# A change to a kernel

A Trainium2 kernel in Tile. Each change is traced through the code before it is run; then its result is given, and at the end why.

## The inputs

From the reference program:

~~~python
D_MODEL = 1024
BATCH = 1
SEQ = 2048
DEPTH = 1
HEAD_DIM = 64
N_HEADS = D_MODEL // HEAD_DIM
N_SB_HEADS = N_HEADS // 2
N_CA_HEADS = N_HEADS - N_SB_HEADS
D_SB = N_SB_HEADS * HEAD_DIM
D_CA = N_CA_HEADS * HEAD_DIM
D_IN = 3 * D_SB + 3 * D_CA
D_FF = 4 * D_MODEL
CHUNK = 64
LEFT_CHUNKS = 8
BAND = (LEFT_CHUNKS + 1) * CHUNK
REL_CLIP = 128
N_REL = 2 * REL_CLIP + 1
Q_BLOCK = 128
EPS = 1e-6
NEG_INF = -1e30
kernel_name = "hybrid_stickbreak_chunkrel_adaln_encoder"
_drawn_inputs = setup_inputs
def setup_inputs(seed: int = 0) -> dict:
    key = jax.random.key(seed)
    ks = jax.random.split(key, 16)
    f32 = jnp.float32
    x = jax.random.normal(ks[0], (BATCH, SEQ, D_MODEL), f32)
    c = jax.random.normal(ks[1], (BATCH, D_MODEL), f32)
    g_norm1 = 1.0 + 0.01 * jax.random.normal(ks[2], (DEPTH, D_MODEL), f32)
    w_in = jax.random.normal(ks[3], (DEPTH, D_MODEL, D_IN), f32) * D_MODEL ** -0.5
    g_q = 1.0 + 0.01 * jax.random.normal(ks[4], (DEPTH, HEAD_DIM), f32)
    g_k = 1.0 + 0.01 * jax.random.normal(ks[5], (DEPTH, HEAD_DIM), f32)
    rel_bias = 0.1 * jax.random.normal(ks[6], (DEPTH, N_CA_HEADS, N_REL), f32)
    w_o = jax.random.normal(ks[7], (DEPTH, D_MODEL, D_MODEL), f32) * D_MODEL ** -0.5
    g_norm2 = 1.0 + 0.01 * jax.random.normal(ks[8], (DEPTH, D_MODEL), f32)
    w1 = jax.random.normal(ks[9], (DEPTH, D_MODEL, D_FF), f32) * D_MODEL ** -0.5
    w2 = jax.random.normal(ks[10], (DEPTH, D_FF, D_MODEL), f32) * D_FF ** -0.5
    w_ada = jax.random.normal(ks[11], (DEPTH, D_MODEL, 6 * D_MODEL), f32) * (0.5 * D_MODEL ** -0.5)
    b_ada = 0.01 * jax.random.normal(ks[12], (DEPTH, 6 * D_MODEL), f32)
    return {"x": x, "c": c, "g_norm1": g_norm1, "w_in": w_in, "g_q": g_q, "g_k": g_k,
            "rel_bias": rel_bias, "w_o": w_o, "g_norm2": g_norm2, "w1": w1, "w2": w2,
            "w_ada": w_ada, "b_ada": b_ada}
def setup_inputs(seed=0):
    import zlib
    import numpy as np
    out = dict(_drawn_inputs(seed))
    spreads = {}
    factors = {'g_norm1': 8.0, 'g_q': 8.0, 'g_k': 8.0, 'rel_bias': 8.0, 'g_norm2': 8.0, 'b_ada': 3.443}
    for name, (base, spread) in spreads.items():
        noise = np.random.default_rng([zlib.crc32(name.encode()), seed]).standard_normal(out[name].shape)
        drawn = base * np.exp(spread * noise) if base else spread * noise
        out[name] = __import__('jax').numpy.asarray(drawn.astype(out[name].dtype))
    for name, factor in factors.items():
        out[name] = (out[name] * factor).astype(out[name].dtype)
    return out
~~~

## The kernel

This version passes the check below. Parts that the changes do not touch are left out, as marked.

~~~python
from contextlib import ExitStack
from itertools import product
import concourse.bass as bass
import concourse.tile as tile
from concourse import mybir
from concourse.masks import make_identity
from concourse._compat import with_exitstack
F32 = mybir.dt.float32
F32R = mybir.dt.float32r
BF16 = mybir.dt.bfloat16
AF = mybir.ActivationFunctionType
ALU = mybir.AluOpType
AX = mybir.AxisListType
PSUM = bass.MemoryType.PSUM
DRAM = bass.MemoryType.DRAM
P = 128
# ... lines 17 to 22 left out
TB = 512
NTB = S // TB
CW = 256
# ... lines 26 to 33 left out
class Banks:
    def __init__(self, *homes):
        self.homes = list(homes)
    def tile(self, shape, dtype, tag, name):
        pl, tag, bufs = self.homes.pop(0)
        self.homes.append((pl, tag, bufs))
        return pl.tile(shape, dtype, tag=tag, name=name, bufs=bufs)
class Later:
    def __init__(self):
        self.jobs = []
    def add(self, ticks, job):
        self.jobs.append([ticks, job])
# ... lines 46 to 52 left out
    def flush(self):
        while self.jobs:
            self.jobs.pop(0)[1]()
@with_exitstack
def encoder_kernel(ctx, tc, xT, c, g1, g2, w_in, w_rest, gqk, bias, w_o, w1, w2, w_ada, b_ada, out):
    nc = tc.nc
# ... lines 59 to 65 stand in the diff
    rows = {}
    ring = ctx.enter_context(tc.tile_pool(name="ring", bufs=3))
    padr = ctx.enter_context(tc.tile_pool(name="padr", bufs=1, side="right"))
    padr.tile([P, 56], F32, tag="pad", name="padr")
    pz = ctx.enter_context(tc.tile_pool(name="pz", bufs=4, space=PSUM))
    zb, db = (pz, "z", 4), (pz, "ps", 2)
# ... lines 72 to 75 left out
        return {i: dram.tile(shape, F32, name=name + "_".join(map(str, i))) for i in product(*map(range, counts))}
# ... lines 77 to 84 left out
    scr_b = scratch("scr_b", [P, WIN], NH)
# ... lines 86 to 102 left out
    small = {t: [cols[:, 8 * (4 * i + j) : 8 * (4 * i + j) + 1] for j in range(4)] for i, t in enumerate(("m0", "m1", "l", "r"))}
    def column(tag):
        small[tag].append(small[tag].pop(0))
# ... lines 106 to 129 left out
        pv = pp.tile([P, TB], F32, tag="ps", name=f"pv{tg}")
# ... lines 131 to 152 left out
        pr = pp.tile([P, TB], F32, tag="ps", name=f"pr{tg}")
# ... lines 154 to 163 left out
    def mm3(ps, st_hi, st_lo, mv_hi, mv_lo, first, last, more=False):
        pe.matmul(ps, st_hi, mv_hi, start=first, stop=False, skip_group_check=more)
        pe.matmul(ps, st_hi, mv_lo, start=False, stop=False, skip_group_check=more)
        pe.matmul(ps, st_lo, mv_hi, start=False, stop=last, skip_group_check=more)
    def store_qk(kind, ca, ps, st, pair, tb, g=None):
# ... lines 169 to 173 left out
        at = (ca, tb, pair)
# ... lines 175 to 179 left out
    def load_residual(g, n, pl):
        xr = temp(f"xr{g}_{n}") if drain else pl.tile([P, TB], F32, tag="xr", name=f"xr{g}_{n}")
        sp.dma_start(xr, xT[n * P : (n + 1) * P, g * TB : (g + 1) * TB])
        return xr
    CAQK, VALS = (6, 8), (4, 10)
    WT = 9
    pa, er = ctx.enter_context(ExitStack()), ctx.enter_context(ExitStack())
    if True:
        xp = er.enter_context(tc.tile_pool(name="xp", bufs=KT + 2, side="right"))
        adaw = er.enter_context(tc.tile_pool(name="adaw", bufs=4, side="right"))
        hp = er.enter_context(tc.tile_pool(name="hp", bufs=1, side="right"))
        np_ = pa.enter_context(tc.tile_pool(name="np_", bufs=2))
# ... lines 192 to 264 left out
                    ps = pp.tile([P, TB], F32, tag="ps", name=f"pq{nm}_{n}")
# ... lines 266 to 281 left out
                ps = pp.tile([P, TB], F32, tag="ps", name=f"pt{nm}_{tt}")
# ... lines 283 to 312 left out
                t = np_.tile([P, NH], F32, tag="ct", name=f"ct{nm}_{tt}")
# ... lines 314 to 324 left out
                        pt = pq.tile([P, TB], F32, tag="ps", name=f"px{nm}_{n}")
# ... lines 326 to 331 left out
        def prepare_wo(n):
            raw = stp.tile([P, KT, P], F32, tag="bg", name=f"wo{n}", bufs=2)
            sp.dma_start(raw, w_o[n])
            def rest():
# ... lines 336 to 340 left out
        def prepare_bias(h):
            b = stp.tile([P, WIN], F32, tag="bg", name=f"b{h}", bufs=2)
            sp.dma_start(b, bias[h])
            def rest():
# ... lines 345 to 393 left out
        idle = pq.tile([P, TB], F32, tag="ps", name="idle")
# ... lines 395 to 402 left out
        def load_first(k):
            if k % 2 == 0:
                wraw.append(ring.tile([P, 2, 3, CW], F32, tag="r8", name=f"wf{k}"))
# ... lines 406 to 425 left out
        wide = hp.tile([P, KT, 2, 2, CW], F32R, tag="hp", name="wide")
# ... lines 427 to 443 left out
        pss = [b.tile([P, TB], F32, tag="ps", name=f"pq{p}_3_{n}") for b, (p, n) in zip((pp, pp, pq) * 2, product(first, range(2)))]
# ... lines 445 to 456 left out
        for k in range(KT):
# ... lines 458 to 462 left out
            rest = norm_apply(0, xts[3][k], k, hts[3], np_, "a3") if k else None
            for j in (KT + k + 1, k + 1) if k + 1 < KT else ():
                ada_column(j, adas[j])
                if rest:
                    rest = rest()
# ... lines 468 to 554 left out
        for _, job in todo:
# ... lines 556 to 561 left out
    if True:
# ... lines 563 to 608 left out
        def wait(steps, job):
            soon.append(job if steps == 1 else lambda: wait(steps - 1, job))
# ... lines 611 to 618 left out
        class Unit:
# ... lines 620 to 624 left out
            def transposes(self, j):
                kb, q0, q1 = self.blocks[j]
                nm = f"{self.nm}_{kb}"
                wt = pz.tile([P, TB], F32, tag="z", name=f"wt{nm}")
                for qi in range(q0, q1):
                    pe.transpose(wt[:, qi * P : (qi + 1) * P], self.weights(qi, kb), ident)
                self.wt[j] = wt
            def parts(self, j):
# ... lines 633 to 637 left out
                cols = slice(q0 * P, q1 * P)
                split(wh[:, cols], wl[:, cols], wt[:, cols])
                self.wt[j] = (wh, wl, cols, kb)
            def values(self, j):
# ... lines 642 to 644 left out
                wh, wl, cols, kb = self.wt.pop(j)
                end = self.last and j == len(self.blocks) - 1
                pe.matmul(self.acc[:, cols], self.v[:, kb, :], wh[:, cols], start=self.first and j == 0, stop=False)
                pe.matmul(self.acc[:, cols], self.v[:, kb, :], wl[:, cols], start=False, stop=end)
                if end:
                    soon.append(lambda: finish(self))
        class SB(Unit):
# ... lines 652 to 659 left out
            def load(self):
# ... lines 661 to 672 left out
            def scores(self, qi):
                nm = f"{self.nm}_{qi}"
                c0 = qi * P if self.diag else 0
                n = TB - c0
                self.z = z = pz.tile([P, TB], F32, tag="z", name=f"z{nm}")
                qs = slice(qi * P, (qi + 1) * P)
                pe.matmul(z[:, :n], self.q[:, 0, qs], self.k[:, c0:], start=True, stop=False)
                pe.matmul(z[:, :n], self.q[:, 1, qs], self.k[:, c0:], start=False, stop=True)
            def soft1(self, qi):
                nm = f"{self.nm}_{qi}"
                c0 = qi * P if self.diag else 0
# ... lines 684 to 688 left out
                before = ones[:, 0:1] if self.diag else self.carry[qi]
                pool.tensor_copy(pt[:, 0:1], before)
                op, begin = (ALU.max, masked[:, :n]) if self.diag else (ALU.add, zero.to_broadcast([P, n]))
                dve.tensor_tensor_scan(
                    pt[:, 1 : n + 1], z[:, :n], begin, 1.0 if self.diag else before, op0=ALU.mult, op1=op,
                )
                pool.tensor_tensor(w[:, :n], pt[:, :n], pt[:, 1 : n + 1], op=ALU.subtract)
                self.carry[qi] = pt[:, n : n + 1]
                self.ws.append((w, c0))
            def soft2(self, qi):
                pass
            def weights(self, qi, kb):
                w, c0 = self.ws[qi]
                return w[:, kb * P - c0 : (kb + 1) * P - c0]
        class CA(Unit):
            ca = 1
            def __init__(self, h, g):
# ... lines 706 to 711 stand in the diff
                h, g, nk = self.h, self.g, self.nk
                self.q = load_q(1, h, g)
                if g == 3:
                    k, self.bt = pend["ca"]
# ... lines 716 to 718 left out
                self.bt = op.tile([P, WIN], F32, tag="bias", name=f"bias{h}_{g}", bufs=2)
                n = min(WIN, nk)
                sp.dma_start(self.bt[:, :n], scr_b[h,][:, :n])
                pend["ca"] = self.k, self.bt
            def load_values(self):
                if self.g == 3:
                    self.v = pend["cav"][:, TB // P :]
                    return
# ... lines 727 to 741 stand in the diff
                ks = slice(qi * P, qi * P + hn)
                for l in range(2):
                    pe.matmul(z[:, :hn], self.q[:, l, qi * P : (qi + 1) * P], self.k[:, ks], start=l == 0, stop=l == 1)
            def tail(self, qi):
                nm = f"{self.nm}_{qi}"
                n, hn = self.size(qi)
                s = zp.tile([P, WIN], F32, tag="p", name=f"s{nm}")
# ... lines 749 to 755 stand in the diff
                nm = f"{self.nm}_{qi}"
                n, hn = self.size(qi)
                if qi == 0:
                    self.sm = {}
                    self.tail(0)
                self.s, m = self.sm.pop(qi)
                self.m = column("m1")
                dve.tensor_tensor_reduce(
                    self.s[:, :hn], self.z[:, :hn], self.bt[:, :hn], -1.0, m, ALU.add, ALU.min, self.m
                )
                if qi < STEPS - 1:
                    self.tail(qi + 1)
            def soft2(self, qi):
                nm = f"{self.nm}_{qi}"
                n = min(WIN, self.nk - qi * P)
                e = zw.tile([P, WIN], F32, tag="w", name=f"e{nm}")
# ... lines 772 to 774 left out
                self.ws.append(e)
# ... lines 776 to 778 left out
                first.append(scale)
            def weights(self, qi, kb):
                return self.ws[qi][:, (kb - qi) * P : (kb - qi + 1) * P]
        RESTS = {"wait": 4, "start": 0}
# ... lines 783 to 785 left out
        class Filler:
# ... lines 787 to 790 left out
            def fetch(self, n):
                while len(self.tiles) < n:
                    pl = (hx2, hxp, hxp)[turn[0] % 3]
                    turn[0] += 1
                    for k in range(len(self.tiles), len(self.tiles) + KT // 2):
                        t = pl.tile([P, 2, TB], F32R, tag="hx", name=f"fx{turn[0]}_{k}")
                        sp.dma_start(t.bitcast(F32), self.src(k))
                        self.tiles.append(t)
            def ahead(self):
                if self.src:
                    self.fetch(KT // 2)
                self.load()
            def load(self):
                if self.loaders:
                    self.ws.append(self.loaders.pop(0)())
            def first(self):
                while self.loaders:
                    self.load()
                return self.ws
            def moving(self):
                if self.src:
                    self.fetch(KT)
                return self.tiles
        def fill_qkv(self, tb, ht, pieces):
            self.tiles = ht or []
            wide = [p for p in pieces if p in VALS]
# ... lines 817 to 828 left out
            def loads(piece):
                if piece not in wide:
# ... lines 831 to 837 left out
            plan = {}
            for n, piece in enumerate(pieces[1:], 1):
                at, old = banks.index((n, 0)) - 1, pieces[n - 1]
# ... lines 841 to 858 left out
                ps = dense.tile([P, TB], F32, tag="ps", name=f"p{nm}")
# ... lines 860 to 892 left out
        def outproj(self, g):
            def load(n):
# ... lines 895 to 914 left out
                ps = dense.tile([P, TB], F32, tag="ps", name=f"po{g}_{n}")
# ... lines 916 to 922 left out
        def finish_row(g, n, ps, xr):
# ... lines 924 to 944 left out
            def spread(y):
                dg = norm_diagonal(op, y, f"m{g}")
                later.add(2, lambda: third(dg))
            def third(dg):
                pr = dense.tile([P, TB], F32, tag="ps", name=f"prm{g}")
# ... lines 950 to 956 left out
        STEPS = 4
# ... lines 958 to 968 left out
        rest = 0
        late, soon, first = [], [], []
        def fill(part, more=0):
# ... lines 972 to 974 left out
            rest = max(0, rest - 1)
            while credit >= 1 and filler and not rest:
# ... lines 977 to 982 left out
                elif callable(got):
                    soon.append(got)
                    rest = 1
                elif got in RESTS:
                    rest = RESTS[got]
# ... lines 988 to 995 left out
        def load(u):
# ... lines 997 to 1003 left out
            u.load()
# ... lines 1005 to 1008 left out
        for u in units[:AHEAD]:
            load(u)
        for _ in range(2):
            filler[0].load()
# ... lines 1013 to 1031 left out
        steps = [(u, st) for u in units for st in range(STEPS)]
        turns = {STEPS * n: 4 if u.ca else 8 for n, u in enumerate(units) if n and u.ca != units[n - 1].ca}
        for i in range(len(steps) + LAG):
            if i % STEPS == 0:
                if i // STEPS + AHEAD < len(units):
                    load(units[i // STEPS + AHEAD])
            vi = i - VST
            if vi >= 0 and vi % STEPS == 0 and vi // STEPS < len(units):
                units[vi // STEPS].load_values()
            front, fs = steps[i] if i < len(steps) else (None, 0)
            back, bs = steps[i - LAG] if i >= LAG else (None, 0)
# ... lines 1043 to 1045 left out
            if back is not None:
                nb = len(back.blocks)
                js = range(nb * bs // STEPS, nb * (bs + 1) // STEPS)
# ... lines 1049 to 1052 left out
            while first:
                first.pop(0)()
            for j in js:
                back.parts(j)
                late.append((back, j))
# ... lines 1058 to 1061 left out
            while len(late) > AVLAG:
                value(*late.pop(0))
            if i + 1 < len(steps):
                u, st = steps[i + 1]
# ... lines 1066 to 1070 left out
        while soon:
            soon.pop(0)()
        later.flush()
    sp = osp
    drain.append(True)
# ... lines 1076 to 1083 stand in the diff
    HP = NP // 2
    CN = TB // 2
    scr_t = {(i, pr): dram.tile([P, HP, CN], F32, name=f"scr_t{i}_{pr}") for i in DOUBLE for pr in (3, 5, 6, 7)}
    scr_hid = scratch("scr_hid", [P, 2, TB], 2, 8, NP // 2)
    scr_s = scratch("scr_s", [P, 2, TB], 7, NP // 2)
    pm = ctx.enter_context(ExitStack())
    if True:
        opp = pm.enter_context(tc.tile_pool(name="opp", bufs=8, side="right"))
        tp = pm.enter_context(tc.tile_pool(name="tp", bufs=7, side="right"))
        spare = pm.enter_context(tc.tile_pool(name="spare", bufs=1, side="right"))
        accp = pm.enter_context(tc.tile_pool(name="accp", bufs=12, side="right"))
        hop = {k: pm.enter_context(tc.tile_pool(name=f"hop{k}", bufs=1, side="right")) for k in range(2)}
# ... lines 1096 to 1098 left out
        def operand(src, nm, eng=None, dst=None):
# ... lines 1100 to 1103 left out
        def raw_pair(shape, dtype, name):
            homes.append(homes.pop(0))
            return homes[-1].tile(shape, dtype, tag="r8", name=name)
        def column_sum(eng, out, a, b, op):
            eng.tensor_tensor(out, a, b, op=op)
            return out
        def temp(nm):
            return tp.tile([P, TB], F32, tag="t", name=f"t{nm}")
        def kept(nm):
            return accp.tile([P, TB], F32, tag="c", name=f"c{nm}")
        def bank(nm, banks=pp):
            return banks.tile([P, TB], F32, tag="ps", name=f"ps{nm}")
        steps, jobs = [], {}
        def at(n, job):
            jobs.setdefault(n, []).append(job)
        hops = {}
        def norm2(tb, step):
            acc = rp.tile([P, TB], F32, tag="r", name=f"r{tb}")
            xs = {}
            def load(k):
                xs[k] = temp(f"xn{tb}_{k}")
                sp.dma_start(xs[k], scr_x[tb, k])
            def add(k):
                x = xs.pop(k)
# ... lines 1128 to 1139 left out
            for k in range(KT):
                at(step + 3 * k, lambda k=k: load(k))
                at(step + 3 * k + 4, lambda k=k: add(k))
            at(step + 3 * KT + 4, lambda: later.add(3, second))
        def right_blocks(mb, k, home):
            y = {}
            tiles = [(nm, 2 * mb + tb, k + HK * kk) for nm, tb, kk in (("11", 1, 0), ("12", 0, 0), ("21", 1, 1), ("22", 0, 1))]
            def load():
                for nm, tb, kk in tiles:
                    y[nm] = home(f"y{mb}_{k}_{nm}")
# ... lines 1150 to 1155 left out
            def less(nm, a, b):
                column_sum(dve, y[nm], y[a], y[b], ALU.subtract)
# ... lines 1158 to 1169 left out
            def begin():
# ... lines 1171 to 1181 left out
            def rest():
# ... lines 1183 to 1199 left out
        class First(Step):
            pair, others = {}, {}
# ... lines 1202 to 1207 left out
            def prepare(self, home=None):
                if (home is None) != (self.tiles > 0):
                    return
                d, i = First.pair[self.mb, self.j], self.i
                self.w = operand(d[OUTER_NAME.get(i, i)], f"w{self.nm}", dst=home)
            def load(self):
                d, j = First.pair.setdefault((self.mb, self.j), {}), self.j
                if not d:
                    t = raw_pair([P, 2, KT, P], F32, f"w1_{self.mb}_{j}")
                    for s in range(2):
                        d[s] = t[:, s]
                        sp.dma_start(d[s], w1[2 * j + s])
                        d[f"{s + 1}1"] = d[s][:, 0:HK, :].rearrange("p k f -> p (k f)")
                        d[f"{s + 1}2"] = d[s][:, HK:KT, :].rearrange("p k f -> p (k f)")
                return d
            def fetch(self, m=None):
                d = self.load()
                for n in range(4) if m is None else (m,):
                    pr, a, b, op = ((5, "21", "22", ALU.add), (6, 5, "11", ALU.subtract), (3, "12", 6, ALU.subtract), (7, "11", "21", ALU.subtract))[n]
                    d[pr] = column_sum(dve, d["21"] if pr == 7 else temp(f"s{self.nm}_{pr}"), d[a], d[b], op)
                return d
            def run(self):
                d, i, nm = First.pair[self.mb, self.j], self.i, self.nm
                home = HOME[i]
                if i in (1, 5):
                    d["ps", i] = bank(nm, fresh)
                ps, begun = d["ps", home], i not in (1, 5)
                for k in range(HK):
                    ks = slice(k * P, (k + 1) * P)
                    h = hops[i, k]
                    mm3(
                        ps, self.w[:, 0, ks], self.w[:, 1, ks], h[:, 0, :], h[:, 1, :],
                        k == 0 and not begun, k == HK - 1, begun,
# ... lines 1241 to 1244 left out
                if i in (5, 6):
                    d["p", i] = kept(f"p{nm}")
                    act.copy(d["p", i], ps)
                if i == 3:
                    d["c12"] = self.hidden(column_sum(dve, d["p", 6], ps, d["p", 6], ALU.add))
                if i == 7:
                    d["c22"] = self.hidden(column_sum(dve, d["p", 5], ps, d["p", 5], ALU.add), 3)
                if i == 2:
                    c11 = self.hidden(kept(f"y{nm}"), 1, ps)
                    def rest():
                        c12, c22 = d["c12"], d["c22"]
                        t1 = column_sum(dve, kept(f"a{nm}"), c12, c11, ALU.subtract)
                        self.keep(5, t1)
                        d["t2"] = column_sum(dve, kept(f"b{nm}"), c22, t1, ALU.subtract)
                        self.keep(6, d["t2"])
                        self.keep(7, column_sum(dve, c12, c22, c12, ALU.subtract))
                    later.add(3, rest)
                if i == 4:
                    c21 = self.hidden(kept(f"z{nm}"), 2, ps)
                    def end():
                        self.keep(4, column_sum(dve, kept(f"e{nm}"), c21, d["t2"], ALU.subtract))
                        del First.pair[self.mb, self.j]
                    later.add(3, end)
# ... lines 1268 to 1278 left out
            def keep(self, i, src):
                dst = scr_hid[self.mb, i, self.j // 2][:, self.j % 2, :]
                o = First.others.pop((self.mb, self.j, i), None)
                if o is None:
                    sp.dma_start(dst, src)
                    return
                column_sum(dve, o, src, o, ALU.subtract)
                later.add(2, lambda: sp.dma_start(dst, o))
            def other(self, i):
                o = First.others[self.mb, self.j, i] = temp(f"o{self.nm}_{i}")
                sp.dma_start(o, scr_hid[1, i, self.j // 2][:, self.j % 2, :])
        def second_sums(j, step):
            t = []
            def load():
                t.append(raw_pair([P, 2, 2, TB], F32, f"w2s_{j}"))
                for s in range(2):
                    sp.dma_start(t[0][:, s].rearrange("p r n -> p (r n)"), w2[2 * j + s])
            def out(i, dst, a, b, op):
                tile = {nm: t[0][:, s, r, :] for nm, s, r in (("11", 0, 0), ("21", 0, 1), ("12", 1, 0), ("22", 1, 1))}
                column_sum(dve, tile[dst], tile[a], tile[b], op)
                later.add(2, lambda: sp.dma_start(scr_s[i - 1 if i < 7 else 0, j // 2][:, j % 2, :], tile[dst]))
            at(step - (6 if j else 0), load)
# ... lines 1301 to 1307 stand in the diff
            def __init__(self, mb, i, j):
                self.mb, self.i, self.j, self.nm = mb, i, j, f"{mb}_{i}_{j}"
            def load(self):
                mb, i, j = self.mb, self.i, self.j
                t = raw_pair([P, 2, 2, TB], F32, f"hw{self.nm}")
# ... lines 1313 to 1326 left out
            def run(self):
                mb, i, j = self.mb, self.i, self.j
                if j == 0:
                    Second.banks[i] = [bank(f"{self.nm}_{n}") for n in range(HK)]
                for n in range(HK):
                    ns = slice(n * P, (n + 1) * P)
                    mm3(
                        Second.banks[i][n], self.w[:, 0, ns], self.w[:, 1, ns], self.h[:, 0, :], self.h[:, 1, :],
                        j == 0, j == NP - 1,
                    )
                if j == NP - 1:
                    for n in range(HK):
                        self.out(n, Second.banks[i][n])
            def out(self, n, ps):
                mb, i, d = self.mb, self.i, Second.whole
                if i == 1:
                    d["s", n] = kept(f"s{self.nm}_{n}")
# ... lines 1344 to 1351 stand in the diff
            tb = 2 * mb + odd
            return t[n * P : (n + 1) * P, tb * TB : (tb + 1) * TB]
        def update(mb, r, odd, loads, adds, home=None, last=False):
            xs = {}
            def fetch(n):
                xs[n] = x = (home or temp)(f"xu{mb}_{r}{odd}_{n}")
                sp.dma_start(x, scr_x[2 * mb + odd, HK * r + n])
            def add(n):
                x, row = xs[n], HK * r + n
                weigh(x, Second.whole["s", n], row)
                dst = rows_of(out, mb, row, odd) if last else scr_x[2 * mb + odd, row]
                later.add(3, lambda: sp.dma_start(dst, x))
            for n in range(HK):
                at(loads[n], lambda n=n: fetch(n))
                at(adds[n], lambda n=n: add(n))
# ... lines 1367 to 1396 stand in the diff
                    j = HP * a + 2 * m
                    for q in range(2):
                        sp.dma_start(t[0][:, a, q, :], w2[2 * (j + q) + s][:, r * TB : (r + 1) * TB])
            def sums(pr, dst, a, b, op):
# ... lines 1401 to 1411 stand in the diff
                self.i, self.q, self.pr, self.k = i, q, OUTER[q], k
                self.nm = f"{i}_{self.pr}_{k}"
                self.tiles, self.frees = 2 - k % 2, 1 + k % 2
            def load(self):
                i, pr = self.i, self.pr
                t = Outer.raws[i, pr] = raw_pair([P, HP, CN], F32, f"l{self.nm}")
                if (i, pr) in scr_t:
# ... lines 1419 to 1425 stand in the diff
                    return
                r, s = {2: (0, 1), 4: (1, 1)}[i]
                src = w2.rearrange("(j s) p d -> s p j d", s=2)[s]
                sp.dma_start(t, src[:, HP * a : HP * (a + 1), r * TB + h * CN : r * TB + (h + 1) * CN])
            def prepare(self):
                i, k = self.i, self.k
                self.r = operand(halves[self.pr, k // 2][:, k % 2, :], f"r{self.nm}")
                if k % 2 == 0:
                    o = Outer.l = opp.tile([P, 2, 2, CN], F32R, tag="op", name=f"ol{self.nm}")
                    split(o[:, 0], o[:, 1], Outer.raws[i, self.pr][:, k : k + 2, :])
                self.l = Outer.l
            def run(self):
                pr, k = self.pr, self.k
                home = HOME[pr]
                for n in range(2):
                    if k == 0 and pr in (1, 5):
                        Outer.banks[pr, n] = bank(f"{self.nm}_{n}", fresh)
                    ps = Outer.banks[home, n]
                    ns = slice(n * P, (n + 1) * P)
                    begun = pr not in (1, 5)
                    mm3(
                        ps, self.l[:, 0, k % 2, ns], self.l[:, 1, k % 2, ns], self.r[:, 0, :], self.r[:, 1, :],
                        k == 0 and not begun, k == HP - 1, begun,
                    )
                if k == HP - 1:
                    for n in range(2):
                        self.end(n)
            def end(self, n):
                pr, ps = self.pr, Outer.banks[HOME[self.pr], n]
                if pr == 1:
                    Outer.banks[6, n] = bank(f"{self.nm}_s{n}", seeded)
                    act.copy(Outer.banks[6, n], ps)
                for b, done in {5: (("22", 0),), 6: (("12", 0),), 3: (("12", 1),), 7: (("22", 1),), 2: (("11", 1),), 4: (("21", 1),)}.get(pr, ()):
                    for x, mb, row, odd, last in Outer.outs[b, n]:
                        weigh(x, ps, row)
                        if done:
# ... lines 1462 to 1475 stand in the diff
            t = halves[pr, g] = hop[g].tile([P, 2, TB], F32, tag=f"h{pr}_{g}", name=f"r{i}_{pr}_{g}")
            sp.dma_start(t, scr_hid[mb, i, HP // 2 * a + g])
        def half_sum(i, pr, g):
            x, y = {6: (3, 5), 7: (6, 1), 4: (2, 6)}[pr]
            t = hop[g].tile([P, 2, TB], F32, tag=f"h{pr}_{g}", name=f"r{i}_{pr}_{g}")
            column_sum(dve, t, halves[x, g], halves[y, g], ALU.subtract)
            halves[pr, g] = t
        def outer(i, plan):
            f = len(steps)
            steps.extend(Outer(i, q, k) for q in range(7) for k in range(HP))
            for g in range(HP // 2):
                for pr, (begin, gap) in plan["load"].items():
                    at(begin + gap * g, lambda pr=pr, g=g: half(i, pr, g))
                for pr, (begin, gap) in plan["sum"].items():
                    at(begin + gap * g, lambda pr=pr, g=g: half_sum(i, pr, g))
            for q in range(7):
                at(f + HP * q - 12, steps[f + HP * q].load)
            for pr, b in ((5, "22"), (6, "12"), (2, "11"), (4, "21")):
                s = steps[f + HP * OUTER.index(pr)]
                at(f + HP * OUTER.index(pr) + (1 if b == "22" else -5), lambda s=s, b=b: s.load_x(b))
            return f
        class Mixed(Step):
            parts = {}
            def __init__(self, g, n, at):
                self.g, self.n = g, n
                self.tiles = 0 if at else KT
                self.frees = KT if at == KT - 1 else 0
            def fetch(self, *ks):
                for k in range(*ks):
                    m = Mixed.parts[k] = opp.tile([P, 2, TB], F32R, tag="op", name=f"opm{self.g}_{k}")
                    sp.dma_start(m.bitcast(F32), scr_m[self.g, k])
            def load(self):
                g, n = self.g, self.n
                self.w = resident.pop(n, None)
# ... lines 1510 to 1512 left out
            def load_row(self):
                g, n = self.g, self.n
                self.xr = kept(f"xr{g}_{n}")
                sp.dma_start(self.xr, xT[n * P : (n + 1) * P, g * TB : (g + 1) * TB])
            def run(self):
# ... lines 1518 to 1525 left out
                later.add(2, stores.pop())
        LEFT = 3
        steps += [Mixed(0, (KT - LEFT + n) % KT, n) for n in range(KT)]
        for n in range(KT):
            steps[n].then = lambda n=n: (
                steps[n + LEFT].load() if n + LEFT < KT else steps[KT].load() if n + LEFT == KT else None
            )
        for mb in (1, 0):
            begin = len(steps)
            steps += [First(mb, j, i) for j in range(NP) for i in OUTER]
            end = len(steps)
            for j in range(NP):
# ... lines 1538 to 1565 stand in the diff
        def plain_loads(f, leads):
            for m in range(0, NP, 2):
                at(f + m - (leads.pop(0) if leads else 7), steps[f + m].load)
        f = plain(0, 1)
        plain_loads(f, [9])
# ... lines 1571 to 1583 stand in the diff
                blocks[k][n]()
        left = filler.pop(0)
        def row():
            while force(left) is False:
                pass
            while len(stores) > 2:
                stores.pop(0)()
            return force(left)
        steps[0].fetch(0, KT // 2)
        row()
        row()
        some(0, 0)
        steps[0].fetch(KT // 2, KT - 2)
        row()
        some(0, 1)
        steps[0].fetch(KT - 2, KT)
        row()
        some(0, 2)
        some(1, 0)
        while row() is not None:
            pass
        while stores:
            stores.pop(0)()
        hx.close()
        hop.update({k: pm.enter_context(tc.tile_pool(name=f"hop{k}", bufs=1)) for k in (2, 3)})
        for n in set(resident) - set(range(KT - LEFT, KT)):
            del resident[n]
        for m in range(LEFT):
            steps[m].load()
        pieces = ((0, 3), (1, 1)), ((1, 2), (2, 0)), ((1, 3), (2, 1)), ((2, 2), (3, 0)), ((2, 3), (3, 1)), ((3, 2),), ((3, 3),)
        for n, now in enumerate(pieces):
            for k, m in now:
                at(n, lambda k=k, m=m: some(k, m))
        ready, used = KT, 0
        ahead = iter(steps[1:])
        nxt = next(ahead)
        for n, s in enumerate(steps):
# ... lines 1621 to 1624 left out
            for m in (0, 1) if n == 0 else (n + 1,):
                if m < KT:
                    steps[m].load_row()
            for job in jobs.get(n, ()):
                job()
            if n == KT - 1:
                firsts = spare.tile([P, 2, 2, TB], F32R, tag="r8", name="opr")
                steps[KT].prepare(firsts[:, 0])
                steps[KT].fetch(0)
                steps[KT + 1].prepare(firsts[:, 1])
                for m in range(1, 4):
                    steps[KT].fetch(m)
# ... lines 1637 to 1675 left out
~~~

## The check

Each version is built for the chip and then run in the instruction-level simulator with its race detector on. The run must end, and the outputs must be finite and agree with the reference within bounds. A version can fail by a data race, a semaphore race, a deadlock, NaN or inf, wrong values, a read of memory that it has not written, or a refusal by the build. The simulator fills memory that was never written with NaN and refuses most reads of bytes that still belong to an earlier tile. Tile gives a tile its slot at its first write; tiles of one tag take their slots in the order in which the code first writes them, while other ready work may be reordered; a deadlock over slots is found when the kernel is built. The race detector takes semaphore waits and drains, with what follows from them, as order. Queue order serves between TensorE's matmuls and transposes, except in the row-tile case below; on another engine it does not order a compute instruction's write after an earlier compute instruction's read, whatever the distance. It also counts as data races, when nothing orders them, two engines on one PSUM bank and 32-partition quadrant, reads included; two matmuls from different row tiles of one tiling mode into one bank and quadrant; and two Pool instructions in which different Q7 cores both read or both write the same 16 partitions, the cores being counted from each operand's start partition. A wait on an engine's compute instruction covers its earlier compute instructions. Most reads of SBUF or PSUM bytes last written under another tensor's name are refused, padding included.

## Change 1, to the kernel above

~~~diff
--- before.py
+++ after.py
@@ -59,7 +59,7 @@
     act, dve, pool, sp = nc.scalar, nc.vector, nc.gpsimd, nc.sync
     pe = Ordered(tc, nc.tensor)
     osp = Ordered(tc, nc.sync)
-    WIN = 640
+    WIN, NEAR = 640, 384
     cpool = ctx.enter_context(tc.tile_pool(name="cpool", bufs=1))
     dram = ctx.enter_context(tc.tile_pool(name="dram", bufs=1, space=DRAM))
     rp = ctx.enter_context(tc.tile_pool(name="rp", bufs=2))
@@ -706,6 +706,7 @@
                 super().__init__(h, g, True, True)
                 self.weight = 0.9 * (1 if g < NTB - 1 else 0.75)
                 self.nk = min(2 * TB, S - g * TB)
+                self.tails = {}
                 order = [3] + [kb for kb in (4, 2, 1, 0, 5, 6, 7) if kb < self.nk // P]
                 self.blocks = [(kb, max(0, kb - 4), min(4, kb + 1)) for kb in order]
             def load(self):
@@ -727,15 +728,15 @@
                 self.v = pend["cav"] = load_v(1, self.h, self.g, self.nk // TB, f"{self.g}")
             def size(self, qi):
                 n = min(WIN, self.nk - qi * P)
-                return n, min(n, TB)
+                return n, NEAR if n > TB else n
             def scores(self, qi):
                 nm = f"{self.nm}_{qi}"
                 n, hn = self.size(qi)
-                if qi == 0 and n > hn:
-                    self.tails = pz.tile([P, TB], F32, tag="z", name=f"ct{nm}")
-                    for i in range(STEPS):
-                        t = self.tails[:, i * P : (i + 1) * P]
-                        ks = slice(i * P + TB, i * P + WIN)
+                if qi < 2 and n > hn:
+                    ct = pz.tile([P, 2, WIN - NEAR], F32, tag="z", name=f"ct{nm}")
+                    for i in (2 * qi, 2 * qi + 1):
+                        self.tails[i] = t = ct[:, i % 2, :]
+                        ks = slice(i * P + NEAR, i * P + WIN)
                         for l in range(2):
                             pe.matmul(t, self.q[:, l, i * P : (i + 1) * P], self.k[:, ks], start=l == 0, stop=l == 1)
                 self.z = z = pz.tile([P, TB], F32, tag="z", name=f"cz{nm}")
@@ -749,7 +750,7 @@
                 m = 3e38
                 if n > hn:
                     m = column("m0")
-                    t = self.tails[:, qi * P : (qi + 1) * P]
+                    t = self.tails.pop(qi)
                     dve.tensor_tensor_reduce(s[:, hn:n], t, self.bt[:, hn:n], -1.0, 3e38, ALU.add, ALU.min, m)
                 self.sm[qi] = (s, m)
             def soft1(self, qi):
@@ -1076,8 +1077,8 @@
     ph.close()
     NP = DFF // P // 2
     HK = KT // 2
-    PLAIN = (1, 6, 5)
-    DOUBLE = (7, 2, 3, 4)
+    PLAIN = (1, 6)
+    DOUBLE = (7, 5, 2, 3, 4)
     OUTER = (1, 5, 6, 3, 7, 2, 4)
     OUTER_NAME = {1: "11", 2: "12", 4: "22"}
     HOME = {1: 1, 2: 1, 5: 5, 3: 5, 6: 6, 7: 6, 4: 6}
@@ -1301,7 +1302,7 @@
             sums = ((5, "22", "21", "22", ALU.add), (7, "21", "11", "21", ALU.subtract))
             sums += ((6, "11", "22", "11", ALU.subtract), (3, "12", "12", "11", ALU.subtract))
             for n, x in enumerate(sums):
-                at(step + n + (0 if j else 3), lambda x=x: out(*x))
+                at(step + n // 2 + (-2 if j else 3), lambda x=x: out(*x))
         class Second(Step):
             tiles = frees = 2
             banks, raws, whole = {}, {}, {}
@@ -1344,8 +1345,6 @@
                     act.copy(d["s", n], ps)
                 if i == 6:
                     column_sum(dve, d["s", n], ps, d["s", n], ALU.add)
-                if i == 5:
-                    column_sum(dve, d["s", n], ps, d["s", n], ALU.add)
         def weigh(x, a, n):
             dve.scalar_tensor_tensor(x, a, mod[:, 5 * KT + n : 5 * KT + n + 1], x, op0=ALU.mult, op1=ALU.add)
         def rows_of(t, mb, n, odd):
@@ -1367,30 +1366,16 @@
         def plain(mb, i):
             f = len(steps)
             steps.extend(Second(mb, i, j) for j in range(NP))
-            spread = lambda *ns: [f + n for n in ns]
             if i == 6:
+                spread = lambda *ns: [f + n for n in ns]
                 update(mb, 0, 1, spread(0, 1, 2, 8), spread(4, 5, 6, 12))
-            if i == 5:
-                update(mb, 1, 1, spread(1, 2, 3, 9), spread(6, 7, 8, 13))
-                wide = []
-                def slot(nm):
-                    if not wide:
-                        t = raw_pair([P, HK, TB], F32, nm)
-                        wide.extend(t[:, n, :] for n in range(HK))
-                    return wide.pop(0)
-                if mb:
-                    update(mb, 0, 0, spread(11, 11, 11, 11), spread(16, 16, 17, 17), slot)
-                    update(mb, 1, 0, spread(13, 13, 14, 14), spread(18, 18, 19, 19), kept)
-                else:
-                    update(mb, 0, 0, spread(11, 12, 13, 14), spread(16, 17, 18, 19))
-                    update(mb, 1, 0, spread(15, 16, 17, 21), spread(20, 21, 22, 25), None, True)
             return f
         def outer_sums(i, m, step):
             t = []
             def load():
                 t.append(raw_pair([P, 2, 2, TB], F32, f"wt{i}_{m}"))
                 for a in range(2):
-                    if i in (3, 7):
+                    if i in (3, 7, 5):
                         sp.dma_start(t[0][:, a], scr_s[i - 1 if i < 7 else 0, HP // 2 * a + m])
                         continue
                     r, s = {2: (0, 1), 4: (1, 1)}[i]
@@ -1401,11 +1386,11 @@
                 v = {nm: t[0][:, h, :, c * CN : (c + 1) * CN] for nm, h, c in (("11", 0, 0), ("12", 1, 0), ("21", 0, 1), ("22", 1, 1))}
                 column_sum(dve, v[dst], v[a], v[b], op)
                 later.add(2, lambda: sp.dma_start(scr_t[i, pr][:, 2 * m : 2 * m + 2, :], v[dst]))
-            at(step - 6, load)
+            at(step - (3 if i == 2 else 6), load)
             todo = ((5, "22", "21", "22", ALU.add), (7, "21", "11", "21", ALU.subtract))
             todo += ((6, "11", "22", "11", ALU.subtract), (3, "12", "12", "11", ALU.subtract))
             for n, x in enumerate(todo):
-                at(step + n, lambda x=x: sums(*x))
+                at(step + (n // 2 if i == 2 else n), lambda x=x: sums(*x))
         class Outer(Step):
             raws, banks, outs = {}, {}, {}
             def __init__(self, i, q, k):
@@ -1419,7 +1404,7 @@
                     sp.dma_start(t, scr_t[i, pr])
                     return
                 a, h = {1: (0, 0), 2: (1, 0), 4: (1, 1)}[pr]
-                if i in (3, 7):
+                if i in (3, 7, 5):
                     for m in range(HP // 2):
                         src = scr_s[i - 1 if i < 7 else 0, HP // 2 * a + m]
                         sp.dma_start(t[:, 2 * m : 2 * m + 2], src[:, :, h * CN : (h + 1) * CN])
@@ -1462,14 +1447,14 @@
                             dst = rows_of(out, mb, row, odd) if last else scr_x[2 * mb + odd, row]
                             later.add(2, lambda dst=dst, x=x: sp.dma_start(dst, x))
             def load_x(self, b):
-                home = kept if self.i == 7 and b in ("22", "11") else temp
+                home = kept if self.i in (5, 7) and b in ("22", "11") else temp
                 for n in range(2):
                     Outer.outs[b, n] = []
-                    for r, odd in {2: ((0, 1),), 3: ((0, 0),), 4: ((1, 1),), 7: ((1, 1), (1, 0))}[self.i]:
+                    for r, odd in {2: ((0, 1),), 3: ((0, 0),), 4: ((1, 1),), 7: ((1, 1), (1, 0)), 5: ((0, 0), (1, 0))}[self.i]:
                         mb, row = 2 - int(b[1]), HK * r + 2 * (int(b[0]) - 1) + n
                         x = home(f"xo{self.i}_{b}_{n}{odd}")
                         sp.dma_start(x, scr_x[2 * mb + odd, row])
-                        Outer.outs[b, n].append((x, mb, row, odd, self.i != 7 or (mb and not odd)))
+                        Outer.outs[b, n].append((x, mb, row, odd, self.i in (2, 3, 4) or (self.i == 5 and mb and r)))
         halves = {}
         def half(i, pr, g):
             mb, a = {1: (1, 0), 5: (0, 0), 3: (0, 1), 2: (1, 1)}[pr]
@@ -1538,28 +1523,34 @@
                 f = steps[begin + 7 * j]
                 if mb:
                     second_sums(j, begin + 7 * j + 2)
+                    if j in (4, 7, 10, 13):
+                        outer_sums(2, j // 3 - 1, begin + 7 * j + 4)
                 else:
-                    outer_sums(DOUBLE[j // 4], j % 4, begin + 7 * j + 5)
+                    outer_sums((7, 5, 3, 4)[j // 4], j % 4, begin + 7 * j + 5)
                     if j < HP:
-                        for i, n in ((3, 2), (2, 5), (7, 2), (4, 5)):
+                        for i, n in ((3, 2), (2, 5), (7, 2), (4, 5), (5, 3)):
                             at(begin + 7 * j + n, lambda i=i, f=f: f.other(i))
                 if j > mb:
-                    at(begin + max(7 * j - 13, 2 if mb else -6), f.load)
+                    at(begin + max(7 * j - 11, 2 if mb else -6), f.load)
                 if j > mb or mb and j:
                     for m in range(4):
-                        at(begin + (m + 1 if mb and j == 1 else 7 * j - 9 + (m if j > 1 else 0)), lambda f=f, m=m: f.fetch(m))
+                        at(begin + (m + 1 if mb and j == 1 else 7 * j - 7 + m if j > 1 else 7 * j - 9), lambda f=f, m=m: f.fetch(m))
             if mb:
                 norm2(1, begin + 18)
                 norm2(0, begin + 48)
                 for k in range(HK):
-                    begins = end + 1 + 10 * k
-                    pieces = right_blocks(0, k, temp)
+                    begins = end + 7 * k
+                    pieces = right_blocks(0, k, kept if k % 2 else temp)
                     for n, m in ((0, 0), (4, 4), (5, 5), (6, 6), (7, 2), (9, 3)):
                         at(begins + n, pieces[m])
                 for i in PLAIN:
                     plain(1, i)
                 for n in range(end, len(steps), 2):
                     at(n - 7 - max(0, end + 4 - n) // 2, steps[n].load)
+                rest = len(steps)
+                for n, (r, odd) in enumerate(((0, 0), (1, 1), (1, 0))):
+                    at_row = rest + 58 + 8 * n
+                    update(1, r, odd, range(at_row, at_row + 8, 2), range(at_row + 4, at_row + 12, 2))
             else:
                 at(begin - 8, steps[begin].load)
                 at(begin - 6, steps[begin].fetch)
@@ -1571,13 +1562,19 @@
         e = len(steps)
         plan = {"load": {1: (f - 5, 1), 5: (f - 1, 1), 3: (f + 4, 2), 2: (f + 18, 2)}}
         plan["sum"] = {6: (f + 9, 2), 7: (f + 13, 2), 4: (f + 44, 2)}
-        for i, p in ((7, 6), (2, 5), (3, None), (4, None)):
+        for i in DOUBLE:
             f = outer(i, plan)
             e = len(steps)
-            if p:
-                plain_loads(plain(0, p), [12, 11, 11, 11, 9, 8])
+            if i == 7:
+                plain_loads(plain(0, 6), [12, 11, 11, 11, 9, 8])
+            spread = lambda *ns: [f + n for n in ns]
+            if i == 2:
+                update(0, 0, 0, spread(3, 7, 11, 15), spread(8, 12, 16, 20))
+                update(0, 1, 1, spread(31, 35, 39, 43), spread(36, 40, 44, 48))
+            if i == 3:
+                update(0, 1, 0, spread(12, 16, 20, 24), spread(17, 21, 25, 29), None, True)
             plan = {"load": {1: (f + 6, 2), 5: (f + 17, 2), 3: (f + 30, 2), 2: (f + 46, 2)}}
-            plan["sum"] = {6: (e + 1 if i == 7 else f + 38, 2), 7: (e + 4, 2), 4: (e + 8, 2)}
+            plan["sum"] = {6: (e + 1 if i in (7, 5) else f + 38, 2), 7: (e + 4, 2), 4: (e + 8, 2)}
         blocks = [right_blocks(1, k, kept if k else temp) for k in range(HK)]
         def some(k, *ns):
             for n in ns:
~~~

### Trace

1. Hunks in order.
 - `WIN, NEAR = 640, 384`: a constant.
 - `self.tails = {}`: per-unit dict.
 - `size`/`scores`/`tail`: the CA window is split 384+256 instead of 512+128; PSUM tag "z" gets two `ct` tiles per unit.
 - `PLAIN`/`DOUBLE`: product 5 moves from `Second` to `Outer`; `scr_t` gains four DRAM tiles.
 - `second_sums` issues sums at `step + n // 2 - 2` for j > 0.
 - `Second.out`/`plain` lose the 5 branches.
 - `outer_sums`, `Outer.load`: 5 reads `scr_s`; i=2 is timed differently.
 - `load_x`: destinations and `last` flags; tags "c" and "t".
 - Loop over `mb`: `outer_sums(2)` moves into mb=1, `other(5)` is added, `load`/`fetch` run two steps later, `right_blocks` is repacked, three updates are added.
 - Final loop: order 7, 6, 5, 2, 3, 4, with updates inside 2 and 3.

2. Shapes of `ct`. `[P, 2, WIN - NEAR]` F32 is 2·256·4 = 2048 bytes, one bank. For g<3, nk=1024, so n = min(640, 1024-128qi) = 640 for every qi (qi=3 gives 640) and hn=384. For g=3, n = 512, 384, 256, 128, never above TB, so hn=n and there is no tail. Keys for i=3 are 768..1024, inside nk. `s[:, 384:640]`, `bt[:, 384:640]` and `t` are all 256 wide, and `cz` is written and read over 384 columns.

3. Are tails ready when popped? `scores(0)` sets tails 0 and 1; `soft1(0)` pops 0 and 1 through `self.tail(0)` and `self.tail(qi + 1)`. `scores(1)` sets 2 and 3; `soft1(1)` reads its own `z`, so `scores(1)` precedes it, and pops 2; `soft1(2)` pops 3. Every key is written first, and popped once.

4. Two accumulation groups in one bank: does the second `start` spoil the first? Each pair l=0, 1 closes before the next begins. The Trainium skill's PSUM page says `first_mm` clears bits, not data, so the finished half stays. Both halves are written before any tail reads the bank.

5. "z" has 4 slots. ct0 is last read in `soft1(0)`, before ct1 is written in `scores(1)`. ct1 then lives to `soft1(2)`, beside one `cz` and the `wt` tiles of a step (8 blocks over 4 steps, 2 each): 4. The old `ct` lived across the same span. Its readers are all written before the next unit's `ct`, so no slot cycle appears.

6. Arithmetic of moving product 5. Old: (0,1)=p1+p2, since `update` in plain 6 runs at f+4..12, before `out` adds p6; (1,1)=p1+p6+p7+p4; (0,0)=p1+p6+p5+p3; (1,0)=p1+p6+p5+p7. New: s=p1+p6 is added to (0,0), (1,1) and (1,0), and `5: ((0, 0), (1, 0))` adds p5. The totals match.

7. Which write goes to `out`? (0,1): i=2; (0,0): i=3; (1,1): i=4. (1,0) for mb=1: update, 7, then 5 with `mb and r` true. For mb=0 it is 7, 5, then `update(0, 1, 0, ..., True)` inside 3. Each last write follows the other contributions.

8. Is s of mb=1 still there? The updates sit at rest+58..rest+84, inside the 112 `First` steps of mb=0; plain(0,1) replaces `whole` only later. For mb=0, s stays through i=3's f+29, and nothing rewrites it after plain(0,6).

9. Sources for outer 5. `scr_s` index 4 is written by `out(5, ...)` in mb=1. `scr_t[5, pr]` is written at j=4..7 of mb=0 and `scr_t[2, pr]` at j=4, 7, 10, 13 with m = 0..3. `half` for pr 5 wants mb=0, a=0 as a difference; `(5, 3)` with j<HP gives `other(5)` and `keep` subtracts. `self.keep(5, t1)` comes after step 7j+3, so its key exists.

10. "c" has 12 slots. i=7 and 5: "22" holds 4 from f+9 to f+41, "11" 4 from f+35 to f+49, and s 4: 12 exactly. In mb=0 `First`, near 7j+9 the code-order live set is about z, b, e, two new p, and s: 9. `right_blocks` with odd k holds 4 beside s: 8. The limit is met, not exceeded.

11. "t" has 7 slots. In i=2 the update tiles live 8 steps. At f+11: x1 to x3, "22" two, "12" two: 7. At f+39: x1 to x3, "22" two, "11" two: 7. At f+43: x2 to x4, "11" two, "21" two: 7. In i=3 at f+20: 3+4 = 7. In mb=1's plains, k=2 blocks hold 4 and the update 3: 7.

12. "t" in mb=0 `First`, j<8: `other` holds o3, o7 from 7j+2, o5 from 7j+3, o2, o4 from 7j+5, stored around 7j+7..7j+11; `fetch` temps start at 7j. With next-period loads near 7j+9 the sum may reach 8. Could in-order sp block on its own later store? The fetched sums d5 and d6 are freed by operand splits, which need no later sp transfer; `hops` are resident. The block therefore drains. The prepare lead is in left-out lines, so some risk remains. The fetch was moved two steps later, which shortens these lives.

13. "r8" raws in mb=1: order is w2s(j), w1(j+1), outer(j) at 7j+1, then w2s(j+1), w1(j+2) at 7j+3. With four slots (three of ring plus spare; the `homes` line is left out), w1(j+2) takes w2s(j)'s slot. Is w2s(j)'s last store issued? Its last sum is at 7j+1, `later.add(2, ...)` gives 7j+3 at the latest if ticks precede jobs, or 7j+2 if they follow. Either way it precedes the load on sp.

14. `fetch` at 7j-7+m serves steps 7j+1+m: lead 8. The mb=1, j=1 case already lives with `m + 1` for step 8+m, lead 7, and opp holds 8 tiles. No missing key follows.

15. Half sums: after 5, `6: e+1` with no plain behind. h3 and h5 are loaded by f+36, sum 7 at e+4 follows sum 6, and product 6 runs at e+16. pr 1 reload at f+6+2g follows sum 7's read at f+4+2g.

16. Weighing: no certain fault was found. The riskiest new access is the added `other(5)` temp under seven "t" slots, closed by splits that free d5 and d6 without sp; a slot deadlock is the remaining possibility. The forecast is a pass.

Verdict before the run: it passes the check (chance of passing: 77 in 100).

### Result

The version deadlocked.

~~~text
DeadlockException: Deadlock detected!
Tile to0_1_1_7_21349 (needed by I-21350, InstDMACopy from kernel.py::33) is waiting for a slot of tag 't' of pool 'tp' (bufs=7); all of that tag's slots are held by to0_0_1_2_21243, to0_0_1_3_21182, to0_0_1_4_21245, to0_0_1_5_21203, to0_0_1_7_21184, to0_1_1_3_21347, ts0_2_1_6_21322.
If the tiles on a line above must be live at the same time, raise bufs= for their tag or give some of them another tag.
  line 1668, in kernel: with tile.TileContext(nc) as tc:
~~~

## Trying a fix

Step 12 reached eight "t" tiles near 7j+9 but wrongly let them drain. In the message, `to0_0_1_2`, 3, 4, 5 and 7 are the five `other` tiles of j=0, `to0_1_1_3` is the next period's first, and `ts0_2_1_6` is `fetch(1)` of j=2: seven. `to0_1_1_7`, also due at begin+9, is the eighth. Its load is ahead of the old tiles' stores on ordered `sp` (`keep` at 7j+8 plus two ticks). Nor can `ts0_2_1_6` go: its reader, the sum for 3, first writes another "t" tile behind the waiting one. The added `(5, 3)` and the later fetches set it off. The loads can follow those stores: product 3 is needed only after 7j+4, 5 and 7 at about 7j+8, and 4 at 7j+9. The first added update, at rest+58, meets the same peak and moves too.

~~~diff
--- before.py
+++ after.py
@@ -1529,5 +1529,5 @@
                     outer_sums((7, 5, 3, 4)[j // 4], j % 4, begin + 7 * j + 5)
                     if j < HP:
-                        for i, n in ((3, 2), (2, 5), (7, 2), (4, 5), (5, 3)):
+                        for i, n in ((3, 4), (7, 5), (5, 5), (2, 5), (4, 6)):
                             at(begin + 7 * j + n, lambda i=i, f=f: f.other(i))
                 if j > mb:
@@ -1550,5 +1550,5 @@
                 rest = len(steps)
                 for n, (r, odd) in enumerate(((0, 0), (1, 1), (1, 0))):
-                    at_row = rest + 58 + 8 * n
+                    at_row = rest + 60 + 8 * n
                     update(1, r, odd, range(at_row, at_row + 8, 2), range(at_row + 4, at_row + 12, 2))
             else:
~~~

At begin+9 five old `other` tiles, `ts0_2_1_6` and the sum for 3 make seven. The next load comes at begin+11, after the stores of 5 and 7, likely due by begin+10. Each key still exists before its `keep`. The moved updates end by rest+86, within 112 steps. Left-out tick order could leave an eighth tile near begin+12, and the early stop may have hidden a later slot fault in the reordered outer products, so a pass is likelier than not. Chance of passing: 64 in 100.

The patched version passed the check.

The pass confirms that the later `other` loads remove the slot cycle; the patched version was not run on a chip. The patch cures the fault by reordering loads, keeps all of change 1, and gives up part of the loads' lead over their uses. When the stores of 2 and 3 are issued rests on left-out lines. The move from `rest + 58` to `rest + 60` was not tested alone, so its need is unproven.

## Why change 1 failed

The rule is Tile's first-write order within a tag: a tile that waits for a slot holds back every tile of its tag written later in the code. A held tile whose reader must first write such a later tile, or stands behind the waiting write on an ordered queue, cannot be freed until that wait ends. Before change 1 the product-3 sum of j=2 ran at begin+7, ahead of the next period's loads, beside four `other` tiles instead of five.

On a chip. The build stops while the instructions are being ordered, so no program exists and nothing reaches a chip.

The trace in hindsight. Step 12 went wrong. It named the right tag and reached 8, then closed the suspicion with "The fetched sums d5 and d6 are freed by operand splits, which need no later sp transfer". It did not list d6's readers: `fetch` prints `(3, "12", 6, ALU.subtract)`, which reads d6 and needs a "t" slot itself.

Putting the jobs of begin+9 in order would have shown this. The loop adds period 1's `other` loads before period 2's `fetch(2)`, which lands at 7·2-7+2 = 9.

Step 12 also said that fetching two steps later "shortens these lives", without asking which "t" writes the move put the sum for 3 behind. Its own store times, 7j+7 to 7j+11, also put some stores after the next period's loads, at 7j+9.

Step 14 checked the lead of the moved `fetch` but not its place among the other "t" writes. Step 16 named a slot deadlock as the remaining possibility, yet repeated the wrong closure as the deciding line.

To carry over. When a change adds tiles to a tag or moves their writes, list the tag's first writes in code order across the period boundary, and for each tile counted as freed list every reader; a reader whose own tile of that tag is written after the waiting one, or which stands behind the waiting write on an ordered queue, cannot free a slot for it.
